# Layer-0 input phase: background generators carried across the eight weight groups, and the first gate projection overlapped with their remainder

A Trainium2 kernel in Tile, reviewed for correctness before it was run.

## The reference

~~~python
import math
import jax, jax.numpy as jnp
from jax import lax
import numpy as np
D_MODEL = 2048
BATCH = 1
SEQ = 512
DEPTH = 2
GRID_W = 64
CTX_LEN = 256
D_MIX = D_MODEL
MLA_V = 128
MLA_NOPE = 128
MLA_ROPE = 64
MLA_W = D_MIX // 2
MLA_HEADS = MLA_W // MLA_V
MLA_Q_RANK = 512
MLA_KV_RANK = 256
MLA_SCALE = (MLA_NOPE + MLA_ROPE) ** -0.5
MLA_QB = 128
LRU_W = D_MIX // 4
LRU_BLOCKS = 8
LRU_BW = LRU_W // LRU_BLOCKS
LRU_CONV = 4
LRU_C = 8.0
RET_HEADS = 4
RET_DH = 128
RET_W = RET_HEADS * RET_DH
RET_CHUNK = 128
RET_K_SCALE = RET_DH ** -0.5
ROPE_BASE = 10000.0
LN_EPS = 1e-5
RMS_EPS = 1e-6
ALPHA = (2 * DEPTH) ** 0.25
BETA = (8 * DEPTH) ** -0.25
SPLITS = (MLA_Q_RANK, MLA_KV_RANK, MLA_ROPE, MLA_W,
          LRU_W, LRU_W,
          RET_W, RET_W, RET_W, RET_W)
MIX_IN = sum(SPLITS)
kernel_name = 'hybrid_mla_rglru_retention_dit'
def layer_norm(x, g=None, b=None):
    xf = x.astype(jnp.float32)
    mu = jnp.mean(xf, axis=-1, keepdims=True)
    var = jnp.mean(jnp.square(xf - mu), axis=-1, keepdims=True)
    y = (xf - mu) * lax.rsqrt(var + LN_EPS)
    if g is not None:
        y = y * g.astype(jnp.float32) + b.astype(jnp.float32)
    return y.astype(x.dtype)
def rms_norm(x, g):
    xf = x.astype(jnp.float32)
    y = xf * lax.rsqrt(jnp.mean(jnp.square(xf), axis=-1, keepdims=True) + RMS_EPS)
    return (y * g.astype(jnp.float32)).astype(x.dtype)
def split_cols(u):
    offsets = np.cumsum(SPLITS)[:-1].tolist()
    return jnp.split(u, offsets, axis=-1)
def ada_mod(cond, w, b):
    m = jax.nn.silu(cond) @ w + b
    return jnp.split(m, 3, axis=-1)
def axial_rope_tables(rows, dim, dtype):
    row = jnp.repeat(jnp.arange(rows, dtype=jnp.float32), GRID_W)
    col = jnp.tile(jnp.arange(GRID_W, dtype=jnp.float32), rows)
    quarter = dim // 4
    inv = ROPE_BASE ** (-jnp.arange(quarter, dtype=jnp.float32) / quarter)
    ang = jnp.stack([row[:, None] * inv, col[:, None] * inv], axis=1)
    return jnp.cos(ang).astype(dtype), jnp.sin(ang).astype(dtype)
def apply_rope(x, cos, sin):
    shp = x.shape
    xr = x.reshape(shp[:-1] + (2, 2, shp[-1] // 4))
    if x.ndim == 4:
        cos, sin = cos[:, None], sin[:, None]
    x1, x2 = xr[..., 0, :], xr[..., 1, :]
    out = jnp.stack([x1 * cos - x2 * sin, x2 * cos + x1 * sin], axis=-2)
    return out.reshape(shp)
def mla_queries(q_lat, g, w_uq):
    B, T, _ = q_lat.shape
    q = (rms_norm(q_lat, g) @ w_uq).reshape(B, T, MLA_HEADS, MLA_NOPE + MLA_ROPE)
    return q[..., :MLA_NOPE], q[..., MLA_NOPE:]
def mla_kv(kv_lat, g, w_ukv):
    B, T, _ = kv_lat.shape
    kv = (rms_norm(kv_lat, g) @ w_ukv).reshape(B, T, MLA_HEADS, MLA_NOPE + MLA_V)
    return kv[..., :MLA_NOPE], kv[..., MLA_NOPE:]
def mla_scores(qn, qr, kn, kr):
    return jnp.einsum('bqhd,bkhd->bhqk', qn, kn) + jnp.einsum('bqhd,bkd->bhqk', qr, kr)
def softmax_attend(s, v):
    p = jax.nn.softmax(s.astype(jnp.float32) * MLA_SCALE, axis=-1).astype(v.dtype)
    return jnp.einsum('bhqk,bkhd->bqhd', p, v)
def mla_latent(qn, qr, kn_all, kr_all, v_all):
    B, T = qn.shape[:2]
    nb = T // MLA_QB
    def to_blocks(a):
        return a.reshape((B, nb, MLA_QB) + a.shape[2:]).swapaxes(0, 1)
    def block(args):
        bqn, bqr = args
        return softmax_attend(mla_scores(bqn, bqr, kn_all, kr_all), v_all)
    o = lax.map(block, (to_blocks(qn), to_blocks(qr)))
    return o.swapaxes(0, 1).reshape(B, T, MLA_W)
def mla_mixer(q_lat, kv_lat, k_rope, gate, q_lat_c, kv_lat_c, k_rope_c, gate_c,
              q_norm_g, kv_norm_g, w_uq, w_ukv, cos, sin, need_ctx_out):
    kn_c, v_c = mla_kv(kv_lat_c, kv_norm_g, w_ukv)
    kn, v = mla_kv(kv_lat, kv_norm_g, w_ukv)
    kr = apply_rope(k_rope, cos, sin)
    qn, qr = mla_queries(q_lat, q_norm_g, w_uq)
    qr = apply_rope(qr, cos, sin)
    kn_all = jnp.concatenate([kn_c, kn], axis=1)
    kr_all = jnp.concatenate([k_rope_c, kr], axis=1)
    v_all = jnp.concatenate([v_c, v], axis=1)
    y = mla_latent(qn, qr, kn_all, kr_all, v_all) * jax.nn.silu(gate)
    yc = None
    if need_ctx_out:
        B, L = q_lat_c.shape[:2]
        qn_c, qr_c = mla_queries(q_lat_c, q_norm_g, w_uq)
        o_c = softmax_attend(mla_scores(qn_c, qr_c, kn_c, k_rope_c), v_c)
        yc = o_c.reshape(B, L, MLA_W) * jax.nn.silu(gate_c)
    return y, yc
def short_conv(x, w, b):
    T = x.shape[1]
    left = LRU_CONV // 2
    xp = jnp.pad(x, ((0, 0), (left, LRU_CONV - 1 - left), (0, 0)))
    return sum(xp[:, k:k + T] * w[k] for k in range(LRU_CONV)) + b
def block_diag(x, w, b):
    B, T, _ = x.shape
    y = jnp.einsum('btgi,gij->btgj', x.reshape(B, T, LRU_BLOCKS, LRU_BW), w)
    return y.reshape(B, T, LRU_W) + b
def rglru_coeffs(x, w_r, b_r, w_i, b_i, lam):
    r = jax.nn.sigmoid(block_diag(x, w_r, b_r))
    i = jax.nn.sigmoid(block_diag(x, w_i, b_i))
    log_a = -LRU_C * r * jax.nn.softplus(-lam)
    a = jnp.exp(log_a)
    return a, jnp.sqrt(-jnp.expm1(2.0 * log_a)) * (i * x)
def _lin_combine(e1, e2):
    a1, b1 = e1
    a2, b2 = e2
    return a1 * a2, a2 * b1 + b2
def linear_scan(a, b, h0, reverse):
    if reverse:
        b = b.at[:, -1].add(a[:, -1] * h0)
    else:
        b = b.at[:, 0].add(a[:, 0] * h0)
    _, h = lax.associative_scan(_lin_combine, (a, b), axis=1, reverse=reverse)
    return h
def rglru_mixer(x_lat, gate, x_ctx, gate_c, conv_w, conv_b, w_r, b_r, w_i, b_i, lam, need_ctx_out):
    xl = short_conv(x_lat, conv_w, conv_b)
    xc = short_conv(x_ctx, conv_w, conv_b)
    outs, outs_c = [], []
    for d, reverse in ((0, False), (1, True)):
        a_c, b_c = rglru_coeffs(xc, w_r[d], b_r[d], w_i[d], b_i[d], lam[d])
        h_c = linear_scan(a_c, b_c, jnp.zeros_like(xc[:, 0]), reverse)
        h_c_last = h_c[:, 0] if reverse else h_c[:, -1]
        a, b = rglru_coeffs(xl, w_r[d], b_r[d], w_i[d], b_i[d], lam[d])
        outs.append(linear_scan(a, b, h_c_last, reverse))
        outs_c.append(h_c)
    y = (outs[0] + outs[1]) * jax.nn.silu(gate)
    yc = (outs_c[0] + outs_c[1]) * jax.nn.silu(gate_c) if need_ctx_out else None
    return y, yc
def retention_dir(q, k, v, log_g, r0, include_diag):
    B, T, H, dk = q.shape
    nc = T // RET_CHUNK
    qc = q.reshape(B, nc, RET_CHUNK, H, dk)
    kc = k.reshape(B, nc, RET_CHUNK, H, dk)
    vc = v.reshape(B, nc, RET_CHUNK, H, v.shape[-1])
    idx = jnp.arange(RET_CHUNK, dtype=jnp.float32)
    diff = idx[:, None] - idx[None, :]
    mask = diff >= 0 if include_diag else diff > 0
    decay = jnp.where(mask[None], jnp.exp(jnp.where(mask, diff, 0.0)[None] * log_g[:, None, None]), 0.0)
    decay = decay.astype(q.dtype)
    s = jnp.einsum('bcqhd,bckhd->bchqk', qc, kc) * decay
    inner = jnp.einsum('bchqk,bckhe->bcqhe', s, vc)
    zeta = jnp.exp((RET_CHUNK - 1 - idx)[:, None] * log_g[None]).astype(q.dtype)
    xi = jnp.exp((idx + 1)[:, None] * log_g[None]).astype(q.dtype)
    g_chunk = jnp.exp(RET_CHUNK * log_g).astype(q.dtype)[:, None, None]
    kv_chunk = jnp.einsum('bckhd,kh,bckhe->bchde', kc, zeta, vc)
    def step(r, kv):
        return g_chunk * r + kv, r
    _, r_prev = lax.scan(step, r0, kv_chunk.swapaxes(0, 1))
    cross = jnp.einsum('bcqhd,qh,cbhde->bcqhe', qc, xi, r_prev)
    return (inner + cross).reshape(B, T, H, v.shape[-1])
def retention_ctx_state(k, v, log_g, reverse):
    L = k.shape[1]
    pos = jnp.arange(L, dtype=jnp.float32)
    expo = pos if reverse else (L - 1 - pos)
    w = jnp.exp(expo[:, None] * log_g[None]).astype(k.dtype)
    return jnp.einsum('blhd,lh,blhe->bhde', k, w, v)
def bidir_retention(q, k, v, log_g, r_f, r_b):
    flip = lambda a: jnp.flip(a, axis=1)
    fwd = retention_dir(q, k, v, log_g[0], r_f, True)
    bwd = flip(retention_dir(flip(q), flip(k), flip(v), log_g[1], r_b, False))
    return fwd + bwd
def head_norm(o):
    B, T = o.shape[:2]
    return layer_norm(o).reshape(B, T, RET_W)
def retention_mixer(q, k, v, gate, q_c, k_c, v_c, gate_c, decay_raw, cos, sin, need_ctx_out):
    log_g = jax.nn.log_sigmoid(decay_raw.astype(jnp.float32))
    heads = lambda a: a.reshape(a.shape[0], a.shape[1], RET_HEADS, RET_DH)
    q = apply_rope(heads(q), cos, sin)
    k = apply_rope(heads(k), cos, sin) * RET_K_SCALE
    v = heads(v)
    kc = heads(k_c) * RET_K_SCALE
    vc = heads(v_c)
    r_f = retention_ctx_state(kc, vc, log_g[0], False)
    r_b = retention_ctx_state(kc, vc, log_g[1], True)
    y = head_norm(bidir_retention(q, k, v, log_g, r_f, r_b)) * jax.nn.silu(gate)
    yc = None
    if need_ctx_out:
        zeros = jnp.zeros_like(r_f)
        yc = head_norm(bidir_retention(heads(q_c), kc, vc, log_g, zeros, zeros)) * jax.nn.silu(gate_c)
    return y, yc
def setup_inputs(seed: int = 0) -> dict:
    key = jax.random.key(seed)
    ks = jax.random.split(key, 22)
    f32 = jnp.float32
    nrm = lambda k, shape, s: jax.random.normal(k, shape, f32) * s
    L = DEPTH
    u = jax.random.uniform(ks[17], (L, 2, LRU_W), f32, 0.9, 0.999)
    a0 = u ** (1.0 / LRU_C)
    lru_lambda = jnp.log(a0) - jnp.log1p(-a0)
    gamma0 = 1.0 - 2.0 ** (-5.0 - jnp.arange(RET_HEADS, dtype=f32))
    ret_decay = jnp.log(gamma0) - jnp.log1p(-gamma0) + nrm(ks[18], (L, 2, RET_HEADS), 0.05)
    return {
        'x': nrm(ks[0], (BATCH, SEQ, D_MODEL), 1.0),
        'c': nrm(ks[1], (BATCH, D_MODEL), 1.0),
        'ctx': nrm(ks[2], (BATCH, CTX_LEN, D_MODEL), 1.0),
        'c_ctx': nrm(ks[3], (D_MODEL,), 1.0),
        'w_ada': nrm(ks[4], (L, D_MODEL, 3 * D_MODEL), 0.5 * D_MODEL ** -0.5),
        'b_ada': nrm(ks[5], (L, 3 * D_MODEL), 0.02),
        'w_in': nrm(ks[6], (L, D_MODEL, MIX_IN), D_MODEL ** -0.5),
        'mla_q_norm_g': 1.0 + nrm(ks[7], (L, MLA_Q_RANK), 0.02),
        'mla_kv_norm_g': 1.0 + nrm(ks[8], (L, MLA_KV_RANK), 0.02),
        'mla_w_uq': nrm(ks[9], (L, MLA_Q_RANK, MLA_HEADS * (MLA_NOPE + MLA_ROPE)), MLA_Q_RANK ** -0.5),
        'mla_w_ukv': nrm(ks[10], (L, MLA_KV_RANK, MLA_HEADS * (MLA_NOPE + MLA_V)), MLA_KV_RANK ** -0.5),
        'lru_conv_w': nrm(ks[11], (L, LRU_CONV, LRU_W), LRU_CONV ** -0.5),
        'lru_conv_b': nrm(ks[12], (L, LRU_W), 0.02),
        'lru_w_r': nrm(ks[13], (L, 2, LRU_BLOCKS, LRU_BW, LRU_BW), LRU_BW ** -0.5),
        'lru_b_r': nrm(ks[14], (L, 2, LRU_W), 0.02),
        'lru_w_i': nrm(ks[15], (L, 2, LRU_BLOCKS, LRU_BW, LRU_BW), LRU_BW ** -0.5),
        'lru_b_i': nrm(ks[16], (L, 2, LRU_W), 0.02),
        'lru_lambda': lru_lambda,
        'ret_decay': ret_decay,
        'w_out': nrm(ks[19], (L, D_MIX, D_MODEL), BETA * D_MIX ** -0.5),
        'ln_g': 1.0 + nrm(ks[20], (L, D_MODEL), 0.02),
        'ln_b': nrm(ks[21], (L, D_MODEL), 0.02),
    }
def reference(x, c, ctx, c_ctx, w_ada, b_ada, w_in, mla_q_norm_g, mla_kv_norm_g, mla_w_uq, mla_w_ukv,
              lru_conv_w, lru_conv_b, lru_w_r, lru_b_r, lru_w_i, lru_b_i, lru_lambda, ret_decay,
              w_out, ln_g, ln_b):
    rows = x.shape[1] // GRID_W
    cos_m, sin_m = axial_rope_tables(rows, MLA_ROPE, x.dtype)
    cos_r, sin_r = axial_rope_tables(rows, RET_DH, x.dtype)
    h = layer_norm(x)
    hc = layer_norm(ctx)
    for l in range(DEPTH):
        need_ctx_out = l < DEPTH - 1
        sh, sc, gt = ada_mod(c, w_ada[l], b_ada[l])
        shc, scc, gtc = ada_mod(c_ctx, w_ada[l], b_ada[l])
        u = split_cols((h * (1.0 + sc[:, None]) + sh[:, None]) @ w_in[l])
        uc = split_cols((hc * (1.0 + scc) + shc) @ w_in[l])
        y_mla, yc_mla = mla_mixer(u[0], u[1], u[2], u[3], uc[0], uc[1], uc[2], uc[3],
                                  mla_q_norm_g[l], mla_kv_norm_g[l], mla_w_uq[l], mla_w_ukv[l],
                                  cos_m, sin_m, need_ctx_out)
        y_lru, yc_lru = rglru_mixer(u[4], u[5], uc[4], uc[5], lru_conv_w[l], lru_conv_b[l],
                                    lru_w_r[l], lru_b_r[l], lru_w_i[l], lru_b_i[l], lru_lambda[l],
                                    need_ctx_out)
        y_ret, yc_ret = retention_mixer(u[6], u[7], u[8], u[9], uc[6], uc[7], uc[8], uc[9],
                                        ret_decay[l], cos_r, sin_r, need_ctx_out)
        y = jnp.concatenate([y_mla, y_lru, y_ret], axis=-1) @ w_out[l]
        h_new = layer_norm(ALPHA * h + gt[:, None] * y, ln_g[l], ln_b[l])
        if need_ctx_out:
            yc = jnp.concatenate([yc_mla, yc_lru, yc_ret], axis=-1) @ w_out[l]
            hc = layer_norm(ALPHA * hc + gtc * yc, ln_g[l], ln_b[l])
        h = h_new
    return h
_drawn_inputs = setup_inputs
def setup_inputs(seed=0):
    import zlib
    import numpy as np
    out = dict(_drawn_inputs(seed))
    spreads = {}
    factors = {'ctx': 3.165,
     'b_ada': 3.589,
     'mla_q_norm_g': 8.0,
     'mla_kv_norm_g': 8.0,
     'mla_w_uq': 8.0,
     'mla_w_ukv': 3.19,
     'lru_conv_b': 5.293,
     'lru_w_r': 3.268,
     'lru_b_r': 21.718,
     'lru_b_i': 8.0,
     'ret_decay': 21.992}
    for name, (base, spread) in spreads.items():
        noise = np.random.default_rng([zlib.crc32(name.encode()), seed]).standard_normal(out[name].shape)
        drawn = base * np.exp(spread * noise) if base else spread * noise
        out[name] = __import__('jax').numpy.asarray(drawn.astype(out[name].dtype))
    for name, factor in factors.items():
        out[name] = (out[name] * factor).astype(out[name].dtype)
    return out
~~~

## The kernel before

This version passed the check below.

Parts that the change does not touch are left out, as marked.

~~~python
import math
from contextlib import ExitStack
import numpy as np
import concourse.bacc as bacc
import concourse.bass as bass
import concourse.tile as tile
from concourse import bass_utils, mybir
from concourse._compat import with_exitstack
F32 = mybir.dt.float32
F32R = mybir.dt.float32r
AF = mybir.ActivationFunctionType
OP = mybir.AluOpType
AX = mybir.AxisListType
P = 128
D = 2048
NK = D // P
DEPTH = 2
T_LAT = 512
T_CTX = 256
GRID_W = 64
ALPHA = (2 * DEPTH) ** 0.25
LN_EPS = 1e-5
RMS_EPS = 1e-6
MLA_SCALE = (128 + 64) ** -0.5
RET_SCALE = 128 ** -0.5
ROPE_BASE = 10000.0
TX = 1408
LATE = 8
EARLY = (5, 6)
SPLIT = 7
POOL = (1, 3, 4, 6, 7)
SLACK = [1.9, 0.3, -0.3, -0.5, 2.5]
RING = (15, 15, 15, 15, 13, 10, 8, 8)
KEEP = {"l": 10, "c": 4}
WHOLE = {3: (0, 1), 4: (2,), 5: (3,), 6: (4,), 7: (5, 6)}
RANK = (2, 1, 0, 3)
ROOM = 1.8
URGENT = 1.5
NT = {"l": T_LAT, "c": T_CTX}
OFF = {"l": 0, "c": 512}
YORD = [8, 9, 10, 11, 12, 13, 14, 15, 0, 1, 2, 3, 4, 5, 6, 7]
PAR = {}
# ... lines 43 to 47 left out
NPAR = _n
RET_PERM = np.array([(m // 32) * 64 + b * 32 + m % 32
# ... lines 50 to 71 left out
def hybrid_kernel(ctx: ExitStack, tc: tile.TileContext, a, out_l):
    nc = tc.nc
    ep = ctx.enter_context
    cst = ep(tc.tile_pool(name="cst", bufs=1))
    wst = ep(tc.tile_pool(name="wst", bufs=3))
    whl = ep(tc.tile_pool(name="whl", bufs=5))
    adp = ep(tc.tile_pool(name="adp", bufs=3))
    bigp = ep(tc.tile_pool(name="bigp", bufs=2))
    lp = ep(tc.tile_pool(name="lp", bufs=48))
    cp = ep(tc.tile_pool(name="cp", bufs=50))
    smp = ep(tc.tile_pool(name="smp", bufs=2))
    psA = ep(tc.tile_pool(name="psA", bufs=2, space=bass.MemoryType.PSUM))
    psB = ep(tc.tile_pool(name="psB", bufs=4, space=bass.MemoryType.PSUM))
    dr = ep(tc.tile_pool(name="dr", bufs=1, space=bass.MemoryType.DRAM))
# ... lines 86 to 88 left out
    def LT(dt=F32):
        return lp.tile([P, 512], dt, name=nm("L"), tag="L")
    def CT(dt=F32):
        return cp.tile([P, 256], dt, name=nm("C"), tag="C")
    def ST(s, dt=F32):
        return LT(dt) if s == "l" else CT(dt)
    def BIG():
        return bigp.tile([P, 1552], F32, name=nm("big"), tag="big")
    def SM(w, tag, bufs=2):
        return smp.tile([P, w], F32, name=nm(tag), tag=tag, bufs=bufs)
# ... lines 99 to 129 left out
    V = Engine(nc.vector, 0.07, 0.00104)
    S = Engine(nc.scalar, 0.1, 0.00085)
    G = Engine(nc.gpsimd, 0.15, 0.0021)
# ... lines 133 to 143 left out
    def psum(pool, w, tag):
        t = pool.tile([P, w], F32, name=nm("p" + tag.lower()), tag=tag)
# ... lines 146 to 180 left out
    class Weights:
        def __init__(self, srcs, packed):
            self.srcs, self.packed, self.n, self.st, self.hl, self.depth = srcs, packed, 0, {}, {}, 5
        def load(self, i):
            if i < len(self.srcs) and i not in self.st:
                st = wst.tile([P, 1024], F32, name=nm("ws"), tag="ws")
                fetch(st, self.srcs[i])
                self.st[i] = st
        def high(self, i):
            if i < 2 * len(self.srcs) and i not in self.hl:
                self.load(i // 2)
                hi = whl.tile([P, 512], F32R, name=nm("wh"), tag="wh")
                lo = whl.tile([P, 512], F32R, name=nm("wl"), tag="wl", bufs=4)
# ... lines 194 to 213 left out
        def prepare(self, i):
            for k in range(self.depth):
                self.high(i + k)
                if k < 4:
                    self.low(i + k)
        def get(self):
            i = self.n
            self.n += 1
# ... lines 222 to 228 left out
    def take(n):
        while banks[0] < n:
            yield 0.3
        banks[0] -= n
    def give(n):
        banks[0] += n
    def spawn(g, alone=False, behind=None):
# ... lines 236 to 252 left out
    busy, urgent = [False], [False]
    def step():
        while later and later[0][0] <= clk[0]:
            later.pop(0)[1]()
# ... lines 257 to 277 left out
    def drain():
        while bg:
            clk[0] += 0.5
            step()
    def mm3(pss, wa, wb, xs, first, last, pause=None):
        for ps, (xh, xl) in zip(pss, xs):
            mm(ps, wa, xh, start=first, stop=False)
# ... lines 285 to 289 left out
    ident = cst.tile([P, P], F32, name="ident")
    fetch(ident, a["ident"])
    cvec = cst.tile([P, NK, 2], F32, name="cvec")
    fetch(cvec, a["cc"])
    par = cst.tile([P, DEPTH, NPAR], F32, name="par")
    fetch(par, a["par"])
    ones = cst.tile([P, P], F32, name="ones")
    V.memset(ones, 1.0 / P)
    one32 = cst.tile([P, 32], F32, name="one32")
# ... lines 299 to 301 left out
    cond2 = cst.tile([P, NK, 2], F32, name="cond2")
    act(cond2, cvec, AF.Silu)
    V.tensor_copy(cond[:, :, 0:2], cond2)
    lns = cst.tile([P, 1], F32, name="lns")
    V.memset(lns, math.log(RET_SCALE))
    tiny = cst.tile([P, 1], F32, name="tiny")
    V.memset(tiny, 1e-35)
    ada = [cst.tile([P, 48, 2], F32, name=f"ada{l}") for l in range(DEPTH)]
    GB = [cst.tile([P, 2, 2, NK], F32, name=f"gb{l}") for l in range(DEPTH)]
    spt = cst.tile([P, 16 * DEPTH], F32, name="spt")
# ... lines 312 to 358 left out
    def ada_rest(blocks):
        todo = [(i, k) for i in range(len(blocks)) for k in range(NK)]
        w = {}
        def load(n):
            if n < len(todo):
                i, k = todo[n]
                w[n] = adp.tile([P, 512], F32, name=nm("aw"), tag="aw")
# ... lines 366 to 369 left out
        for i, (l, b) in enumerate(blocks):
            cs = 1 if l == DEPTH - 1 and b >= 8 else 2
            acc = [adp.tile([P, 512], F32, name=nm("acc"), tag=f"acc{c}", bufs=1) for c in range(cs)]
# ... lines 373 to 395 left out
            copyA(acc[0][0:n, 0:256], ps[0:n, 0:256])
            give(1)
            yield acc[0]
            yield from take(1)
# ... lines 400 to 405 left out
            for c in range(cs):
                tt(o[:, :, :, c], ps[:, 0:2 * n].rearrange("p (t c h r) -> p c h t r", t=2, c=cs, h=2)[:, c, :, :, 0],
                   bias, op=OP.add)
            give(1)
            if b == 11:
                gt_block(l, cs)
# ... lines 412 to 420 left out
    def gb_block(l, j, n):
        for i in range(2):
            G = GB[l][:, i, 0, j:j + n]
            B = GB[l][:, i, 1, j:j + n]
# ... lines 425 to 478 left out
    class Stat:
# ... lines 480 to 485 left out
        def add(self, j, z, shifted=False):
            T = self.T
            if j == 0:
                ps = PB()
                mm(ps[:, :T], ones, z, start=True, stop=True)
                copyA(self.s, ps[:, :T])
            if not shifted:
                tt(z, z, self.s, op=OP.subtract)
            if j == 0:
# ... lines 495 to 503 left out
        def finish(self, eps):
# ... lines 505 to 523 left out
            copyA(self.m, pm[:, :self.T])
            give(2)
            yield self.m
        def norm(self, z, pool=True):
            tt(z, z, self.r, op=OP.mult)
            (G if pool else V).tensor_tensor(z, z, self.m, op=OP.subtract)
    def dram(name, n, w, dt=F32):
        return [dr.tile([P, w], dt, name=f"{name}{i}", tag=f"{name}{i}") for i in range(n)]
# ... lines 532 to 534 left out
    def store(o, i, d=2.0):
        defer(max(ready.get(key(i), 0.0) - clk[0], 0.0) + 0.2, lambda: nc.sync.dma_start(o, i))
    def spill_y(i, s, yh, yl):
        store(yd[s, "h"][i], yh.bitcast(F32))
        store(yd[s, "l"][i], yl.bitcast(F32))
    x = {}
    def xget(s, k):
        while (s, k) not in x:
            clk[0] += 0.5
            step()
        return x[s, k]
    def x_high(l, s, j, z):
        i = 0 if s == "l" else 1
        xm, (xh, xl) = ST(s), pair(s)
        if l > 0:
            act(xm, z, AF.Identity, scale=GB[l][:, i, 0, j:j + 1], bias=GB[l][:, i, 1, j:j + 1])
        else:
            ts(xm, z, GB[l][:, i, 0, j:j + 1], GB[l][:, i, 1, j:j + 1], op0=OP.mult, op1=OP.add)
        copyA(xh, xm)
        return xm, xh, xl
    def x_low(s, j, xm, xh, xl):
        tt(xl, xm, xh.bitcast(F32), op=OP.subtract)
        x[s, j] = (xh, xl)
    OUT = [[(m, "lc" if m >= LATE else "l") for m in range(NK)] + [(m, "c") for m in range(LATE)],
           [(m, "l") for m in (*range(NK), *range(NK - SPLIT, NK))]]
    wsrc, packed = [], set()
    for l in range(DEPTH):
        wsrc += [a["wing"][l, j] for j in range(8)]
        tiles = iter(range(len(mtiles(l))))
        for kind, _ in mtiles(l):
            if kind == "mla_kr":
                packed.add(len(wsrc))
                wsrc += [a["wkr"][l]]
            else:
                i = next(tiles)
                wsrc += [a[f"win{l}"][i, b] for b in range(2)]
        wsrc += [a["wmla"][l, i] for i in range(10)]
        wsrc += [a["wout"][l, m, b] for m, _ in OUT[l] for b in range(2)]
    W = Weights(wsrc, packed)
    def project(xs, segs, o=None):
        if o is None:
            ps = PA()
            o = {s: ps[:, OFF[s]:OFF[s] + NT[s]] for s in segs}
        for b in range(4):
            wh, wl = W.get()
            for kk in range(4):
                k = 4 * b + kk
                c = slice(kk * P, (kk + 1) * P)
                mm3([o[s] for s in segs], wh[:, c], wl[:, c], [xs(s, k) for s in segs], k == 0, k == NK - 1, step)
                step()
        return o
    def project_bank(xs):
        for _ in take(1):
            clk[0] += 0.3
            step()
        ps = PB()
        for k in range(NK):
            if k % 4 == 0:
                wh, wl = W.get()
            c = slice(k % 4 * P, k % 4 * P + P)
            mm3([ps], wh[:, c], wl[:, c], [xs("l", k)], k == 0, k == NK - 1)
            step()
        give(1)
        return {"l": ps}
    def project_packed(xs, segs):
        ps = PA()
        o = {s: ps[:, OFF[s]:OFF[s] + NT[s]] for s in segs}
        for k in range(NK):
            if k % 8 == 0:
                w = W.get()
            c = k % 4 * P
            t = w[k // 4 % 2]
            x_ = {s: xs(s, k) for s in segs}
            for n in range(2):
                for s in segs:
                    mm(o[s], t[:, c:c + P], x_[s][n], start=k == 0 and n == 0, stop=k == NK - 1 and n == 1)
            step()
        return o
    def unpack(pss, s):
# ... lines 614 to 618 left out
    SHUF = [(i + 16) % 32 for i in range(32)]
# ... lines 620 to 628 left out
    def rope_tables(k):
        t = [cst.tile([P, 512], F32, name=nm("cs"), tag=f"cs{i}") for i in range(2)]
# ... lines 631 to 637 left out
    PAD = {"l": 0, "c": 516}
    def lru_pad(pss, b, scale=None):
        G.memset(b[:, 0:2], 0.0)
        G.memset(b[:, 514:518], 0.0)
# ... lines 642 to 648 left out
    def lru(l, j, pad, gate, segs):
        st = LT()
        fetch(st, a["gw"][l, j])
        yield pad
        xc = {}
        for s in "lc":
# ... lines 655 to 662 left out
            yield z
        yield st
        w = yield from split_task({"l": st})
        wh, wl = w["l"]
        HALF = [slice(0, 64), slice(64, 128)]
        xz = [{s: ST(s, F32R) for s in "lc"} for _ in range(2)]
# ... lines 669 to 677 left out
        for d in range(2):
# ... lines 679 to 681 left out
            for b in range(2):
                pss[b, "c"] = pc[:, 256 * b:256 * b + 256]
                c = slice((2 * b + d) * P, (2 * b + d + 1) * P)
                for n, w in enumerate((wh, wl)):
                    for s in "lc":
                        mm(pss[b, s], w[:, c], xz[b][s], start=n == 0, stop=n == 1)
            yield pc
            for gi, bias in ((0, "b_r"), (1, "b_i")):
# ... lines 690 to 694 left out
                yield
            give(3)
        aa, hs = {}, {}
        k8 = []
        for d in range(2):
            k8.append(SM(3, "k8"))
            for i, f in enumerate((-8.0, -16.0, 8.0)):
                ts(k8[d][:, i:i + 1], spt[:, 16 * l + 4 * d + j:16 * l + 4 * d + j + 1], f, None, op0=OP.mult)
# ... lines 703 to 742 left out
        for s in segs:
            spill_y(8 + j, s, *y[s])
    def silu_tiles(pss):
        r = {}
        for s, ps in pss.items():
# ... lines 748 to 756 left out
    def ret_decay(l, h):
        t, u = BIG(), BIG()
        fetch(t[:, :TX], a["xtab"])
        yield t
# ... lines 761 to 779 left out
    def ret_rope(t, cs):
        yield from rope(t["l"], cs)
        t.update((yield from split_task({"l": t["l"]})))
        yield t["l"][1]
        t["ok"] = True
    def ret_vt(raw, v):
        for s, z in list(raw.items()):
# ... lines 787 to 791 left out
            yield pt
            v.update((yield from split_task({s: pt[:, :NT[s]]})))
            give(1)
        yield v["l"][1], v["c"][1]
        v["ok"] = True
    tbusy = [False]
    def ret_head(l, h, q, k, v, gate, segs):
# ... lines 799 to 801 left out
        T = yield from ret_decay(l, h)
# ... lines 803 to 911 left out
    def kr_task(t, cs, kr):
        yield from rope(t["l"], cs)
        kr.update((yield from split_task({"l": t["l"]})))
        kr["c"] = t["c"]
    def small_proj(w, off, xs, segs, pause):
        ps = PA()
        n = len(xs)
# ... lines 919 to 925 left out
    KEYS = [("l", 0), ("l", 1), ("l", 2), ("l", 3), ("c", 0), ("c", 1)]
    class Attention:
        def __init__(self, l, qn, kvn, kr, cs, qsegs, yl):
            self.qn, self.kvn, self.kr, self.cs, self.qsegs = qn, kvn, kr, cs, qsegs
            self.prj = [{} for _ in range(4)]
# ... lines 931 to 943 left out
        def poll(self):
            while True:
# ... lines 946 to 955 left out
                self.after(t, p[3], not p[0])
        def project(self, pr, n):
            o = self.prj[pr]
            if n in (0, 2, 3, 4, 5):
# ... lines 960 to 1063 left out
    class Unit:
# ... lines 1065 to 1094 left out
        def softmax_both(self, ps):
            sm = smp.tile([P, 6], F32, name=nm("softc"), tag="softc", bufs=2)
# ... lines 1097 to 1122 left out
        def softmax(self, ps, qi):
            nkey = len(self.keys) * P
            sc = ps[:, :nkey]
            sm = smp.tile([P, 4], F32, name=nm("soft"), tag="soft", bufs=4)
# ... lines 1127 to 1194 left out
    def out_proj(l, y, stats):
        zs = {s: [] for s in stats}
        held = []
        def xs(s, k):
            if k == 2 and held:
                stats[held[0][0]].add(0, held.pop(0)[1])
            return yget(y[s], YORD[k])
        last = l == DEPTH - 1
        def finish():
            ms = range(NK - SPLIT, NK)
            z = [z for _, z in zs["l"]] + [ST("l") for _ in ms]
            for m in ms:
                fetch(z[m], res["l"][m])
            halved.update(v.tensor.name for v in (*z, stats["l"].sd, stats["l"].sq))
            parts = [stats["l"].part(c) for c in (slice(0, T_CTX), slice(T_CTX, T_LAT))]
            for n, stat in enumerate(parts):
                c = (slice(0, T_CTX), slice(T_CTX, T_LAT))[n]
                for m in ms:
                    ps = PA()[:, c]
                    for k in range(NK):
                        if k % 4 == 0:
                            wh, wl = W.get()
                        if n == 0 and k == 10:
                            tt(z[m], z[m], stats["l"].s, op=OP.subtract)
                        w = slice(k % 4 * P, k % 4 * P + P)
                        yh, yl = y["l"][YORD[k]]
                        mm3([ps], wh[:, w], wl[:, w], [(yh[:, c], yl[:, c])], k == 0, k == NK - 1)
                        step()
                    stt(z[m][:, c], ps, ada[l][:, 32 + m, 0:1], z[m][:, c], op0=OP.mult, op1=OP.add)
                    if n == 0 or m < NK - 1:
                        stat.add(m, z[m][:, c], True)
                    if n == 1 and m < NK - 1:
# ... lines 1227 to 1236 left out
        def close(l, z, stat, zg):
# ... lines 1238 to 1241 left out
            free = [v for t in (PA(),) for v in (t[:, 0:512], t[:, 512:1024])] + [PB() for _ in range(3)]
            st = PB()
            units = [(t, q) for q in range(4) for t in range(n)]
            bank = {}
            def fill(u):
                t, q = u
                if not free:
                    p = PA()
                    free.extend((p[:, 0:512], p[:, 512:1024]))
                bank[u] = free.pop(0)
                for j in range(4):
                    i = zg[4 * q + j][:, t * P:(t + 1) * P]
                    pe_note(bank[u], (i,), 0.11)
                    nc.tensor.matmul(bank[u][:, j * P:(j + 1) * P], i, ident, is_transpose=True, start=j == 0,
                                     stop=False, skip_group_check=True)
            def total(q, v, first):
                for t in range(n):
                    mm(st[:, 2 * t + q:2 * t + q + 1], v[:, t * P:(t + 1) * P], one32[:, 0:1],
                       start=first and q == 0 and t == 0, stop=not first, skip_group_check=True)
            total(0, stat.sd, True)
            total(1, stat.qd, True)
# ... lines 1263 to 1270 left out
            v, t_ = SM(n, "st_v"), SM(n, "st_t")
            sv = st[:, 0:2 * n].rearrange("p (t q) -> p t q", q=2)
            ts(mv[:, :, 0], sv[:, :, 0], -1.0 / D, None, op0=OP.mult)
            ts(v, sv[:, :, 1], 1.0 / D, LN_EPS / ALPHA ** 2, op0=OP.mult, op1=OP.add)
# ... lines 1275 to 1278 left out
            hl = smp.tile([P, n, 2, 3], F32R, name=nm("hl"), tag="hl", bufs=1)
# ... lines 1280 to 1282 left out
            rows = p[0:6, 0:n * P]
            free.append(p[:, 512:1024])
            fill(units[5])
            lhs = CT(F32R)[0:6]
# ... lines 1287 to 1289 left out
            for i, u in enumerate(units):
                if u not in bank:
                    fill(u)
                t, q = u
                for c in range(2):
                    mm(bank[u][:, c * 256:c * 256 + 256], lhs[:, t * P:(t + 1) * P], gbr[2 * q + c],
                       start=False, stop=c == 1, skip_group_check=True)
                o = LT()
                if i % 2:
                    act(o, bank[u], AF.Identity, scale=r[:, t:t + 1])
                else:
                    ts(o, bank[u], r[:, t:t + 1], None, op0=OP.mult)
                nc.sync.dma_start(out_l[1].rearrange("(t p c) -> t p c", p=P, c=D)[t][:, q * 512:q * 512 + 512], o)
        gbr = []
        def norm_rows():
            sel = CT()[0:6]
            fetch(sel[:, 0:2], a["sel"])
            for i in range(8):
# ... lines 1308 to 1312 left out
                ts(lo, lo, sel[:, 1:2], None, op0=OP.mult)
                gbr.append(CT(F32R)[0:6])
                stt(gbr[-1], h.bitcast(F32), sel[:, 0:1], lo, op0=OP.mult, op1=OP.add)
                yield 1
        for m, segs in OUT[l]:
# ... lines 1318 to 1322 left out
            for s in segs:
                fetch(z[s], res[s][m])
            ps = project(xs, segs)
            for s in segs:
                i = 0 if s == "l" else 1
                stt(z[s], ps[s], ada[l][:, 32 + m, i:i + 1], z[s], op0=OP.mult, op1=OP.add)
                zs[s].append((m, z[s]))
                if len(zs[s]) == 1:
                    held.append((s, z[s]))
                else:
                    stats[s].add(len(zs[s]) - 1, z[s])
# ... lines 1334 to 1338 left out
                if len(zs[s]) == NK:
                    spawn(norm_task(l, s, [z for _, z in sorted(zs[s], key=lambda t: t[0])], stats[s]), s == "l")
    def norm_task(l, s, zs, stat, c=slice(0, T_LAT)):
        yield from stat.finish(LN_EPS / ALPHA ** 2)
        last = l == DEPTH - 1
        while not last and ("gb", l + 1) not in done:
            yield 0.5
        h = {}
        for m in range(NK + 2):
# ... lines 1348 to 1350 left out
            if 0 < m <= NK:
                z = zs[m - 1]
                yield z
                if not last:
                    h[m - 1] = x_high(l + 1, s, m - 1, z)
                if last or s == "l":
                    o = z if last else ST(s)
                    act(o, z, AF.Identity, bias=pv(l, "ln_b", m - 1), scale=pv(l, "ln_g", m - 1))
                    store(out_l[0].rearrange("(m p t) -> m p t", m=NK, p=P)[m - 1] if last else res[s][m - 1], o, 0 if last else 2)
            if m > 1 and not last:
                yield h[m - 2][1]
                x_low(s, m - 2, *h.pop(m - 2))
                yield
    ep(tc.manual_schedule())
    AD = Ada([(b,) for b in (8, 9, 10, 11, 0, 12, 1, 13, 2, 14, 3, 15, 4, 5, 6, 7)])
    z0 = {"l": [], "c": []}
    def tokens(j2):
        for j in (2 * j2, 2 * j2 + 1):
            for s, src in (("l", a["xT"]), ("c", a["cT"])):
                z = ST(s)
                fetch(z, src[j])
                z0[s].append(z)
    for j in range(1, 8):
        AD.before[4 * j + 4] = lambda j=j: tokens(j)
        AD.then[4 * j + 4] = lambda j=j: (center(j), add_up(j - 1))
    AD.then[36] = lambda: add_up(7)
    spare, turn = [], iter(range(10 ** 9))
    def slot():
        n = next(turn) % 5
        if n == 0:
            return adp.tile([P, 512], F32, name=nm("aw"), tag="aw")
        if n != 2:
            return LT()
        if not spare:
            b = BIG()
            halved.add(b.tensor.name)
            spare.extend(b[:, 512 * i:512 * i + 512] for i in range(3))
# ... lines 1388 to 1393 left out
    shift = {}
    for s in "lc":
        shift[s] = ST(s)
        ps = PB()
        mm(ps[:, :NT[s]], ones, z0[s][0], start=True, stop=True)
        copyA(shift[s], ps[:, :NT[s]])
    sums = PB()
    squares = {s: [ST(s) for _ in range(4)] for s in "lc"}
    def center(j2):
        for j in (2 * j2, 2 * j2 + 1):
            for s in "lc":
                z = z0[s][j]
                tt(z, z, shift[s], op=OP.subtract)
                act(squares[s][j % 4], z, AF.Square)
    def add_up(j2):
        for j in (2 * j2, 2 * j2 + 1):
            for i, s in enumerate("lc"):
                for n, v in enumerate((z0[s][j], squares[s][j % 4])):
                    g = 64 * i + 32 * n
                    mm(sums[g:g + 32, :NT[s]], one32, v, start=j == 0, stop=j == NK - 1, tile_position=(0, g),
                       skip_group_check=True)
    rstd, rmean = {}, {}
    def statistics():
        sd = LT()
        V.memset(sd[64:128, 256:512], 0.0)
        copyA(sd[0:64], sums[0:64])
        copyA(sd[64:128, 0:256], sums[64:128, 0:256])
        yield
        yield
        yield
        ps = PB()
        for t in range(4):
            transpose(ps[:, t * P:(t + 1) * P], sd[:, t * P:(t + 1) * P])
        tot = CT()[:, 0:16].rearrange("p (t q) -> p t q", q=4)
        V.tensor_reduce(tot, ps.rearrange("p (t q r) -> p t q r", q=4, r=32), axis=AX.X, op=OP.add)
        mu, v, t = SM(6, "st_mu6", 1), SM(6, "st_v6", 1), SM(6, "st_t6", 1)
        for i, c in enumerate((slice(0, 4), slice(4, 6))):
            n = c.stop - c.start
            ts(mu[:, c], tot[:, 0:n, 2 * i], 1.0 / (D * 32), None, op0=OP.mult)
            ts(v[:, c], tot[:, 0:n, 2 * i + 1], 1.0 / (D * 32), LN_EPS, op0=OP.mult, op1=OP.add)
        tt(t, mu, mu, op=OP.mult)
        tt(v, v, t, op=OP.subtract)
        yield
        r = yield from rsq(v, 6)
        tt(mu, mu, r, op=OP.mult)
        yield
        for dst, col in ((rstd, r), (rmean, mu)):
            dst["l"] = LT()
            bc = spread(col[:, 0:4], 4)
            yield
            yield
            copyA(dst["l"], bc)
            yield
            yield
        bc = PB()
        for t in range(4):
            transpose(bc[:, t * P:(t + 1) * P], (r, mu)[t // 2][:, 4 + t % 2:5 + t % 2].to_broadcast([P, P]))
        yield
        for n, dst in enumerate((rstd, rmean)):
            dst["c"] = CT()
            copyA(dst["c"], bc[:, 256 * n:256 * n + 256])
# ... lines 1455 to 1460 left out
    def scaled(j2):
# ... lines 1462 to 1466 left out
        for s, k in ks:
            stt(xt[s, k][1], z0[s][k], GB[0][:, "lc".index(s), 0, k:k + 1], xt[s, k][0].bitcast(F32),
                op0=OP.mult, op1=OP.subtract)
    def whole(j2):
        b_block(2 * j2, 2)
        ks = [(s, k) for k in (2 * j2, 2 * j2 + 1) for s in "lc"]
        for s, k in ks:
            z = z0[s][k]
            tt(z, z, rstd[s], op=OP.mult)
            tt(z, z, rmean[s], op=OP.subtract)
            yield
        h = []
        for s, k in ks:
# ... lines 1480 to 1482 left out
            copyA(xh, xm)
            h.append((xm, xh, xl))
            yield
        for (s, k), v in zip(ks, h):
            x_low(s, k, *v)
            if k < KEEP[s]:
                kept.append((s, k))
            yield
    def group(xps, j2, segs, xs=xget, pause=lambda: None):
        for k in (2 * j2, 2 * j2 + 1):
            wh, wl = W.get()
            for j in range(4):
                c = slice(j * P, (j + 1) * P)
                v = {s: xs(s, k) for s in segs}
                for s in segs:
                    st_ = k == 0 and (s == "l" or j % 2 == 0)
                    mm(xps[j][s], wh[:, c], v[s][0], start=st_, stop=False, skip_group_check=True)
                    mm(xps[j][s], wh[:, c], v[s][1], start=False, stop=False, skip_group_check=True)
                pause()
                for s in segs:
                    mm(xps[j][s], wl[:, c], v[s][0], start=False, stop=k == NK - 1, skip_group_check=True)
                pause()
                step()
    def chain(*gs):
        for g in gs:
            yield from g
    def calls(*fs):
        for f in fs:
            f()
            yield
    def drained(g):
        for _ in g:
            pass
    center(0)
    for n in range(2):
        W.high(n)
        W.low(n)
    for _ in AD.steps(slot, 15):
        pass
    scaled(0)
    xps = group_psum()
    carry = iter(())
    for i in range(8):
        W.depth = (2, 3)[i] if i < 2 else 5
        st = [AD.steps(slot, RING[i]) for _ in range(1 if i == 7 else 2)]
        if i == 0:
            st[0] = chain(st[0], calls(lambda: scaled(1)))
        work = chain(carry, *st)
        also = statistics() if i == 2 else iter(())
        out = kept[:]
        del kept[:]
        if 0 < i < 7:
            scaled(i + 1)
        vec = chain(calls(*[lambda g=carry: drained(g)]), *[whole(j) for j in WHOLE.get(i, ())])
        def pause():
            next(work, None)
            next(also, None)
            if out:
                s, k = out.pop(0)
                nc.sync.dma_start(res[s][k], z0[s][k])
            for _ in range(1 + (i in (3, 7))):
                next(vec, None)
        group(xps, i, "lc", lambda s, k: xt[s, k], pause)
        for _ in chain(work, also) if i == 7 else chain(carry, st[0], also, vec):
            pass
        carry = st[-1]
    bank = {s: PB()[:, :NT[s]] for s in "lc"}
    banks[0] -= 2
    def fix_pads(pads):
        cols = LT()
        cv = cols.rearrange("p (k c) -> p k c", c=32)
        V.memset(cols, 0.0)
        for n in range(2):
            V.tensor_copy(cv[:, :, 2 * n:2 * n + 2], GB[0][:, :, n, :].rearrange("p i k -> p k i"))
        w = {}
        def load(k):
            w[k] = LT()
            fetch(w[k], a["wing"][0, k // 2, :, k % 2 * 512:k % 2 * 512 + 512])
        for k in range(4):
            load(k)
        yield cols
        yield from take(1)
        ps = PB()
        for q in range(4):
            yield [w[4 * q + g] for g in range(4)]
            for g in range(4):
                k = 4 * q + g
                mm(ps[32 * g:32 * g + 32, :], cv[:, k, :], w.pop(k), start=q == 0, stop=q == 3, tile_position=(0, 32 * g))
            if q < 3:
                for g in range(4):
                    load(4 * q + 4 + g)
        yield ps
        ev = LT()
        copyA(ev, ps)
        yield ev
        pt = PB()
        for j in range(4):
            transpose(pt[:, j * P:(j + 1) * P], ev[:, j * P:(j + 1) * P])
        give(1)
        yield pt
        o = CT()[:, 0:16].rearrange("p (j r) -> p j r", j=4)
        V.tensor_reduce(o, pt.rearrange("p (j g r) -> p j r g", j=4, g=4)[:, :, 0:4, :], axis=AX.X, op=OP.add)
        ts(o[:, :, 0:2], o[:, :, 0:2], -1.0, None, op0=OP.mult)
        yield o
        for j in range(4):
            for i, s in enumerate("lc"):
                z = pads[j][:, PAD[s] + 2:PAD[s] + 2 + NT[s]]
                stt(z, rmean[s], o[:, j, i:i + 1], z, op0=OP.mult, op1=OP.add)
                act(z, z, AF.Identity, bias=o[:, j, 2 + i:3 + i])
            yield pads[j]
    pads0 = []
    for j in range(4):
        if j % 2 == 0:
            b = BIG()
        if j == 2:
            for _ in chain(vec, whole(7)):
                pass
        pads0.append(b[:, 776 * (j % 2):776 * (j % 2) + 776])
        lru_pad(xps[j], pads0[j], rstd)
    for k in range(NK):
        for s in "lc":
            if k >= KEEP[s]:
                store(res[s][k], z0[s][k], 0)
    spawn(fix_pads(pads0), True)
    spawn(softplus_neg(), True)
    lanes.append([ada_rest([(0, 8 + b) for b in range(4)] + [(1, b) for b in range(12)]), 0.0])
    for l in range(DEPTH):
        last = l == DEPTH - 1
        qsegs = "l" if last else "lc"
        def proj(segs, o=None):
            return project(xget, segs, o)
        def mla_gates(js, products=lambda: proj(qsegs)):
            for j in js:
                g = silu_tiles(products())
                for s in qsegs:
                    store(gd[s][j], g[s])
        pads = []
        if l == 0:
            pads = pads0
        gates = []
        for j in range(4):
            gates.append({})
            if l == 0:
                spawn(lru(l, j, pads[j], gates[j], qsegs), True)
        if l == 0:
            for j in range(4):
                gates[j].update(silu_tiles(proj(qsegs, None if j else bank)))
                if j == 0:
                    give(2)
        else:
            pa = [PA(), PA()]
            gps = [{"l": pa[j // 2][:, (j % 2) * 512:(j % 2) * 512 + 512]} for j in range(4)]
            for j2 in range(8):
                group(gps, j2, "l")
            for j in range(4):
                gates[j].update(silu_tiles(gps[j]))
            mla_gates([0], lambda: project_bank(xget))
            for j in range(4):
                if j % 2 == 0:
                    b = BIG()
                pads.append(b[:, 776 * (j % 2):776 * (j % 2) + 776])
                lru_pad(proj("lc"), pads[-1])
                spawn(lru(l, j, pads[j], gates[j], qsegs), True)
        mla_gates(range(l, EARLY[l]))
        cs = rope_tables(0)
        for h in range(4):
            q = ret_qk_evac(proj(qsegs))
            spawn(ret_rope(q, cs))
            k = ret_qk_evac(proj("lc"))
            spawn(ret_rope(k, cs))
            v = {}
            spawn(ret_vt(raw_tiles(proj("lc")), v))
            g = silu_tiles(proj(qsegs))
            spawn(ret_head(l, h, q, k, v, g, qsegs))
        cs2 = rope_tables(1)
        kv = [raw_tiles(proj("lc")) for _ in range(2)]
        kvn = [{}, {}]
        spawn(rms(l, "kvg", kv, kvn))
        pss = project_packed(xget, "lc")
        t = {"l": unpack(pss, "l"), "c": psplit(unpack(pss, "c"), "c")}
        kr = {}
        spawn(kr_task(t, cs2, kr))
        ql = [raw_tiles(proj(qsegs)) for _ in range(4)]
        qn = [{} for _ in range(4)]
        spawn(rms(l, "qg", ql, qn))
        mla_gates(range(EARLY[l], 8))
        drain()
        flush()
        y = {s: {} for s in qsegs}
        def reload():
            for i in YORD[:3]:
                y_load("l", i, y["l"])
                yield 1
        at = Attention(l, qn, kvn, kr, cs2, qsegs, y["l"])
        loaded = False
        busy[0] = True
        while at.iS[0] < len(at.units) or at.a < 2:
            if not at.go(True):
                step()
            if not loaded and not at.steps and at.iV > 3 * len(at.units) // 4:
                loaded = True
                spawn(reload())
        while ("gt", l) not in done:
            if not at.go(True):
                step()
        busy[0] = False
        drain()
        agenda.append(at)
        def rest():
            while agenda:
                yield 0.3
            flush()
            if not last:
                for i in YORD:
                    y_load("c", i, y["c"])
                    yield 1
        spawn(rest())
        for i in YORD[3:14]:
            y_load("l", i, y["l"])
        b0, b1 = BIG(), BIG()
        stats = {"l": Stat(T_LAT, [b0[:, 0:512], b0[:, 512:1024], b0[:, 1024:1536], b1[:, 0:512]])}
        if not last:
            stats["c"] = Stat(T_CTX, [b1[:, 512 + 256 * i:768 + 256 * i] for i in range(4)])
            x.clear()
        urgent[0] = ("gb", l + 1) not in done and not last
        out_proj(l, y, stats)
    drain()
    flush()
def rope_table(dim):
# ... lines 1712 to 1715 left out
    col = np.tile(np.arange(GRID_W, dtype=np.float32), rows)
# ... lines 1717 to 1721 left out
def host_arrays(x, c, ctx, c_ctx, w_ada, b_ada, w_in, mla_q_norm_g, mla_kv_norm_g, mla_w_uq, mla_w_ukv,
                lru_conv_w, lru_conv_b, lru_w_r, lru_b_r, lru_w_i, lru_b_i, lru_lambda, ret_decay,
                w_out, ln_g, ln_b):
    L = DEPTH
    cont = np.ascontiguousarray
    def vec(v):
        v = np.asarray(v)
        return v.reshape(L, -1, P).transpose(2, 0, 1)
    A = {}
# ... lines 1731 to 1733 left out
    dec = np.broadcast_to(np.asarray(ret_decay).reshape(L, 8)[None], (P, L, 8))
    parts = {"b_ada": vec(b_ada), "conv_w": vec(lru_conv_w), "conv_b": vec(lru_conv_b), "b_r": vec(lru_b_r),
             "b_i": np.roll(vec(lru_b_i), 64, 0), "lam": vec(lru_lambda), "dec": dec, "qg": vec(mla_q_norm_g),
             "kvg": vec(mla_kv_norm_g), "ln_g": vec(ln_g), "ln_b": vec(ln_b)}
    A["par"] = cont(np.concatenate([parts[k] for k in PAR], axis=2))
    w_ada = np.asarray(w_ada)
# ... lines 1740 to 1773 left out
def build(arrays):
    nc = bacc.Bacc("TRN2", target_bir_lowering=False, num_devices=1)
    a = {k: nc.dram_tensor(k, v.shape, mybir.dt.from_np(v.dtype), kind="ExternalInput").ap() for k, v in arrays.items()}
    o = nc.dram_tensor("out", (2, D * T_CTX), F32, kind="ExternalOutput").ap()
# ... lines 1778 to 1788 left out
~~~

## The change

The change stops draining the statistics and normalisation generators at the end of every weight group, so that VectorE and ScalarE work no longer leaves TensorE idle at group boundaries. `also` and `vec` now live across trips. Each trip holds `vec` back for three pauses, and statistics waits eight pauses before its transposes. The work left after the last group, together with the evacuation of the four LRU accumulators, is spread under the first gate projection through a new `pause` argument of `project`.

~~~diff
--- before.py
+++ after.py
@@ -570,18 +570,18 @@
                 wsrc += [a[f"win{l}"][i, b] for b in range(2)]
         wsrc += [a["wmla"][l, i] for i in range(10)]
         wsrc += [a["wout"][l, m, b] for m, _ in OUT[l] for b in range(2)]
     W = Weights(wsrc, packed)
-    def project(xs, segs, o=None):
+    def project(xs, segs, o=None, pause=None):
         if o is None:
             ps = PA()
             o = {s: ps[:, OFF[s]:OFF[s] + NT[s]] for s in segs}
         for b in range(4):
             wh, wl = W.get()
             for kk in range(4):
                 k = 4 * b + kk
                 c = slice(kk * P, (kk + 1) * P)
-                mm3([o[s] for s in segs], wh[:, c], wl[:, c], [xs(s, k) for s in segs], k == 0, k == NK - 1, step)
+                mm3([o[s] for s in segs], wh[:, c], wl[:, c], [xs(s, k) for s in segs], k == 0, k == NK - 1, pause or step)
                 step()
         return o
     def project_bank(xs):
         for _ in take(1):
@@ -1417,11 +1417,10 @@
         sd = LT()
         V.memset(sd[64:128, 256:512], 0.0)
         copyA(sd[0:64], sums[0:64])
         copyA(sd[64:128, 0:256], sums[64:128, 0:256])
-        yield
-        yield
-        yield
+        for _ in range(8):
+            yield
         ps = PB()
         for t in range(4):
             transpose(ps[:, t * P:(t + 1) * P], sd[:, t * P:(t + 1) * P])
         tot = CT()[:, 0:16].rearrange("p (t q) -> p t q", q=4)
@@ -1520,31 +1519,34 @@
     for _ in AD.steps(slot, 15):
         pass
     scaled(0)
     xps = group_psum()
-    carry = iter(())
+    carry, also, vec = iter(()), iter(()), iter(())
     for i in range(8):
         W.depth = (2, 3)[i] if i < 2 else 5
         st = [AD.steps(slot, RING[i]) for _ in range(1 if i == 7 else 2)]
         if i == 0:
             st[0] = chain(st[0], calls(lambda: scaled(1)))
         work = chain(carry, *st)
-        also = statistics() if i == 2 else iter(())
+        if i == 2:
+            also = statistics()
         out = kept[:]
         del kept[:]
         if 0 < i < 7:
             scaled(i + 1)
-        vec = chain(calls(*[lambda g=carry: drained(g)]), *[whole(j) for j in WHOLE.get(i, ())])
+        vec = chain(vec, calls(lambda g=carry: drained(g)), *[whole(j) for j in WHOLE.get(i, ())])
+        late = iter(range(3))
         def pause():
             next(work, None)
-            next(also, None)
+            if next(also, 0) is None or next(late, None) is not None:
+                return
             if out:
                 s, k = out.pop(0)
                 nc.sync.dma_start(res[s][k], z0[s][k])
             for _ in range(1 + (i in (3, 7))):
                 next(vec, None)
         group(xps, i, "lc", lambda s, k: xt[s, k], pause)
-        for _ in chain(work, also) if i == 7 else chain(carry, st[0], also, vec):
+        for _ in work if i == 7 else chain(carry, st[0]):
             pass
         carry = st[-1]
     bank = {s: PB()[:, :NT[s]] for s in "lc"}
     banks[0] -= 2
@@ -1590,16 +1592,23 @@
                 stt(z, rmean[s], o[:, j, i:i + 1], z, op0=OP.mult, op1=OP.add)
                 act(z, z, AF.Identity, bias=o[:, j, 2 + i:3 + i])
             yield pads[j]
     pads0 = []
-    for j in range(4):
-        if j % 2 == 0:
-            b = BIG()
-        if j == 2:
-            for _ in chain(vec, whole(7)):
-                pass
-        pads0.append(b[:, 776 * (j % 2):776 * (j % 2) + 776])
-        lru_pad(xps[j], pads0[j], rstd)
+    def empty(n):
+        b = BIG()
+        for j in (0, 1):
+            pads0.append(b[:, 776 * j:776 * j + 776])
+            lru_pad(xps[n + j], pads0[-1], rstd)
+            yield
+    rest = chain(vec, empty(0), whole(7), empty(2))
+    def more():
+        for _ in range(3):
+            next(rest, None)
+        step()
+    first_gate = silu_tiles(project(xget, "lc", bank, more))
+    give(2)
+    for _ in rest:
+        pass
     for k in range(NK):
         for s in "lc":
             if k >= KEEP[s]:
                 store(res[s][k], z0[s][k], 0)
@@ -1608,10 +1617,10 @@
     lanes.append([ada_rest([(0, 8 + b) for b in range(4)] + [(1, b) for b in range(12)]), 0.0])
     for l in range(DEPTH):
         last = l == DEPTH - 1
         qsegs = "l" if last else "lc"
-        def proj(segs, o=None):
-            return project(xget, segs, o)
+        def proj(segs):
+            return project(xget, segs)
         def mla_gates(js, products=lambda: proj(qsegs)):
             for j in js:
                 g = silu_tiles(products())
                 for s in qsegs:
@@ -1624,12 +1633,11 @@
             gates.append({})
             if l == 0:
                 spawn(lru(l, j, pads[j], gates[j], qsegs), True)
         if l == 0:
-            for j in range(4):
-                gates[j].update(silu_tiles(proj(qsegs, None if j else bank)))
-                if j == 0:
-                    give(2)
+            gates[0].update(first_gate)
+            for j in range(1, 4):
+                gates[j].update(silu_tiles(proj(qsegs)))
         else:
             pa = [PA(), PA()]
             gps = [{"l": pa[j // 2][:, (j % 2) * 512:(j % 2) * 512 + 512]} for j in range(4)]
             for j2 in range(8):
~~~

## The check

The check is the build for the chip, then a run in the instruction-level simulator with its race detector on. The run must end, and the outputs must be finite and agree with the reference within bounds. The ways it can end:

A. it passes
B. a data race: two accesses to the same memory (SBUF, PSUM or DRAM) that nothing orders, a PSUM bank conflict among them
C. a semaphore race: a wait that different increments can meet, or an increment or clear that is not ordered with a wait and can change what the wait sees
D. deadlock or hang: instructions wait on each other for ever, whether the build finds the cycle, the simulator stops, or the run times out
E. NaN or inf turns up in an output or on the way
F. wrong values: finite, but they differ from the reference by more than the check allows
G. a read of memory that was never written or still holds another tile's data, or an access out of bounds
H. the build refuses the kernel: no space, an operand or instruction that the hardware rules do not allow, or a check of the builder such as low-precision accumulation
I. the chip stops the program with an error

## The review, before the run

**Readiness of x in the overlapped projection.** `xget` spins on `step()`, which never advances `rest`, so a missing entry would hang the build. `more` advances `rest` three times for every `mm3` call, provided the hidden part of `mm3` calls `pause` once. After group 7 only the tail of `whole(6)` should remain. Then come 2 yields of `empty(0)` and 12 of `whole(7)`, about 25 in all. By k = 12 at least 36 advances have been made, so this is safe.

**PSUM.** Four 512-wide and four 256-wide accumulators take six banks, with two c accumulators per bank. `bank` takes two `PB` tiles while `xps` is still live. That makes eight banks, the number the Trainium skill's PSUM page gives. `sums` and the statistics banks have been read out by then. It fits, with nothing to spare.

**Slots.** At the end `lp` holds 32 x tiles, at most 6 z0 tiles, rstd and rmean, two `xm` and a gate, under 48. `cp` holds 32 + 12 + 2 and a few more, under 50. Delayed x tiles offset z0 tiles that are released later. No slot cycle was found.

**Order of ada blocks against `whole`.** `vec` keeps `drained(carry)` ahead of each `whole`, and lag only moves `whole` later. The shift blocks are ready, and `scaled` has already read z0. rstd exists, because the bare yields of `also` make `pause` return before `vec`. Rebinding `rest` later as a function is harmless.

**The residual spill deserves the least trust.** `whole` appends `(s, k)` to `kept` in its last four yields. The next trip takes `out = kept[:]`, clears `kept`, and `pause` issues `nc.sync.dma_start(res[s][k], z0[s][k])`. The loop after the projection stores only `k >= KEEP[s]`, that is l ≥ 10 and c ≥ 4. So l8 and l9, from `whole(4)`, must be in `kept` when trip 7 begins. Before the change, draining `vec` at the end of trip 6 guaranteed that.

Counting the new schedule:
- `group` calls `pause` 2 × 4 × 2 = 16 times per trip.
- `whole` has 12 yields. `calls` adds one per trip.
- `statistics` has at least 8 + 1 + 1 + 8 + 1 = 19 yields, plus those in `rsq`. Trip 2 uses 16, so at least 3 fall in trip 3.
- Trip 3 also loses three pauses to `late`. At most 10 pauses remain, giving 20 advances of `vec`.
- `vec` then holds 1 (trip 2's call, possibly already taken) + 1 + 24 = 25 or 26. At least 5 are left over.
- Trips 4, 5 and 6 each add 13 and consume 16 − 3 = 13. The backlog never shrinks.

At the start of trip 7 at least the last five yields of `whole(4)` are therefore unexecuted. Its yields 9 and 11 append l8 and l9. Both land in `kept` after trip 7 has taken its copy, and no later trip or loop reads `kept`. A larger `rsq` count only lengthens the backlog.

`res["l"][8]` and `res["l"][9]` therefore get no store before layer 0's `out_proj`, which runs `fetch(z[s], res[s][m])` for every m. The only other writer is `norm_task`, which is spawned after all sixteen of those reads. The two fetches read DRAM tiles that were never written. The simulator fills such memory with NaN, which would enter `stt(z[s], ps[s], ...)` and the layer-norm statistics if the read itself were not reported first.

The earlier entries survive. Whole(0) to whole(3) finish in trips 3 to 6 for a moderate `rsq`, and each `out` list has at most 4 entries against 13 usable pauses.

**Numerics.** The arithmetic is unchanged. The order of accumulation in the first gate is the same.

Chances: A 5%, B 2%, C 1%, D 6%, E 14%, F 3%, G 63%, H 5%, I 1%.

Forecast: G

## The result

The version produced NaN or inf.

~~~text
NonfiniteError: res_l8_119 has 65536 nan elements, 100%
~~~

## The repair

A later version passed the same check. Against the failing version:

~~~diff
--- before.py
+++ after.py
@@ -1602,18 +1602,20 @@
     rest = chain(vec, empty(0), whole(7), empty(2))
     def more():
         for _ in range(3):
             next(rest, None)
         step()
     first_gate = silu_tiles(project(xget, "lc", bank, more))
     give(2)
     for _ in rest:
         pass
+    for s, k in kept:
+        store(res[s][k], z0[s][k], 0)
     for k in range(NK):
         for s in "lc":
             if k >= KEEP[s]:
                 store(res[s][k], z0[s][k], 0)
     spawn(fix_pads(pads0), True)
     spawn(softplus_neg(), True)
     lanes.append([ada_rest([(0, 8 + b) for b in range(4)] + [(1, b) for b in range(12)]), 0.0])
     for l in range(DEPTH):
         last = l == DEPTH - 1
~~~

## Why

**The fault.** The residual tiles `res["l"][8]` and `res["l"][9]` are never stored before layer 0's `out_proj` reads them. The store list `kept` is copied once per trip, and the change lets entries be added after the last copy.

In the loop over eight groups, each trip does `out = kept[:]` and `del kept[:]`. `pause` then pops `out` and issues `nc.sync.dma_start(res[s][k], z0[s][k])`. The entries come from `whole`, through `kept.append((s, k))` under `if k < KEEP[s]`. `KEEP` is 10 for l and 4 for c. The later loop stores only `if k >= KEEP[s]`, so l8 and l9 depend on `kept` alone.

**Before the change.** Trips 0 to 6 ended with `chain(carry, st[0], also, vec)`. `WHOLE` gives `whole(4)` (k = 8 and 9) to trip 6, so it finished there. Trip 7 then copied l8 and l9 and stored them.

**After the change.** `vec` is no longer drained at the end of a trip, and its remainder is chained into the next one.
- `group` calls `pause` 2 × 4 × 2 = 16 times per trip.
- `statistics` shows 8 + 1 + 1 + 8 + 1 = 19 yields, besides any in `rsq` and in the lines left out. Trip 2 takes 16, so at least 3 pauses of trip 3 go to it.
- `late` costs trip 3 three more pauses. That leaves at most 10, and at two advances each they give at most 20 advances.
- `vec` then owes 1 + 24 yields for trip 3 and perhaps one from trip 2. At least 5 stay over.
- Trips 4, 5 and 6 each add 1 + 12 = 13 and take at most 16 − 3 = 13, so the backlog stays.

At the start of trip 7 at least the last five yields of `whole(4)` have not been taken. Its last four yields follow the append tests for (l,8), (c,8), (l,9), (c,9). So l8 and l9 enter `kept` after trip 7 has copied and cleared it, and nothing reads the list again.

**The message.** Layer 0's `out_proj` runs `fetch(z[s], res[s][m])` in the order of `OUT[0]`, with m rising from 0. Tiles 0 to 7 were stored, and m = 8 is the first that was not. The only other shown writer of the tile, `norm_task`, is spawned after all sixteen tiles have been read. Memory never written holds NaN in the simulator. The count 65536 is 128 × 512, one whole l tile, which matches "100%".

**The repair.** `for s, k in kept:` with `store(res[s][k], z0[s][k], 0)` stands after the loop that exhausts `rest`. By then every `whole` has finished. `kept` holds just the entries appended after trip 7's copy, so nothing is stored twice. The count above puts l8 and l9 among them, and the message, whose first missing tile is 8, fits l6 and l7 having been stored before. `z0` still holds the normalised values, because in the lines shown `whole` changes it only in its first four steps.

Both added lines work together, and the repair has no unrelated line. It is a cure: it supplies the missing data, and the version with it passed the comparison with the reference. It keeps the new schedule, the carried `vec` and `late`.

**Not settled.** The message names only tile 8. That tile 9 was also missing follows from the code. The message does not name the reading instruction, and the exact backlog depends on `rsq`, which is left out.

## On a chip

By the code, yes: the two fetches would add whatever bytes that DRAM held to the layer-0 output before its layer norm, giving wrong and possibly run-dependent values with no ordering fault to report. The NaN fill belongs to the simulator; what the chip's DRAM would hold is not shown.

## The review in hindsight

The review found the cause and the tile, and chose another letter: G at 63%, with E at 14%. The deciding step was to ask who stores l8 and l9 once `vec` is no longer drained, and then to count 13 yields added against 13 taken in each of trips 4, 5 and 6. That shows the backlog can never clear before trip 7 copies `kept`.

The flaw is in the last step, from cause to symptom. The review wrote that the simulator "fills such memory with NaN, which would enter `stt(z[s], ps[s], ...)` and the layer-norm statistics if the read itself were not reported first." It then bet on a separate report of an unwritten read. For these float32 DRAM tiles, filled with NaN while unwritten, such a read appears as a non-finite value in the tile itself, which is what the tool printed: "res_l8_119 has 65536 nan elements, 100%".

## What to carry to other kernels

When a change lets a generator run past the end of a loop trip, list every side effect the old drain guaranteed by that point, including appends to plain Python lists that a later trip copies and clears. Count yields added against yields consumed per trip: a backlog that starts positive and balances exactly never clears. For each spill tile, check that the stores from all paths cover every index that is later fetched. Here a DRAM tile that was never written was reported by the simulator as NaN in that tensor.
